# Finer hand-off of the second token tile's residual add before each norm (output projection and dense FFN), with an early Silu table load ahead of the experts

A Trainium2 kernel in raw Bass, reviewed for correctness before it was run.

## The reference

~~~python
import jax
import jax.numpy as jnp
from jax import lax
import numpy as np
D_MODEL = 1024
BATCH = 1
SEQ = 256
DEPTH = 2
MIX_WIDTH = 512
N_BRANCHES = 3
EPS = 1e-6
FOX_HEADS = 4
FOX_HEAD_DIM = 128
FOX_BLOCK = 128
FOX_FORGET_BIAS = 2.0
GLA_HEADS = 4
GLA_DK = 64
GLA_DV = 128
GLA_KDIM = GLA_HEADS * GLA_DK
GLA_RANK = 16
GLA_TAU = 16.0
GLA_CHUNK = 64
RET_HEADS = 4
RET_DK = 128
RET_DV = 128
RET_CHUNK = 64
ROPE_BASE = 10000.0
IN_SPLITS = (MIX_WIDTH, MIX_WIDTH, MIX_WIDTH, FOX_HEADS,
             GLA_KDIM, GLA_KDIM, MIX_WIDTH, GLA_RANK, MIX_WIDTH,
             MIX_WIDTH, MIX_WIDTH, MIX_WIDTH, MIX_WIDTH)
D_IN = sum(IN_SPLITS)
D_FF = 2816
N_EXPERTS = 8
TOP_K = 2
D_FF_EXPERT = 3584
N_DENSE = (DEPTH + 1) // 2
N_MOE = DEPTH // 2
kernel_name = 'fox_gla_retnet_gated_hybrid_moe'
def rmsnorm(x, g):
    xf = x.astype(jnp.float32)
    y = xf * lax.rsqrt(jnp.mean(xf * xf, axis=-1, keepdims=True) + EPS)
    return (y * g.astype(jnp.float32)).astype(x.dtype)
def head_rmsnorm(o):
    return o * lax.rsqrt(jnp.mean(o * o, axis=-1, keepdims=True) + EPS)
def head_groupnorm(o):
    mu = jnp.mean(o, axis=-1, keepdims=True)
    var = jnp.mean(jnp.square(o - mu), axis=-1, keepdims=True)
    return (o - mu) * lax.rsqrt(var + EPS)
def split_heads(t, n):
    b, s, _ = t.shape
    return t.reshape(b, s, n, -1).transpose(0, 2, 1, 3)
def merge_heads(t):
    b, n, s, d = t.shape
    return t.transpose(0, 2, 1, 3).reshape(b, s, n * d)
def to_chunks(t, c):
    b, h, s, d = t.shape
    return t.reshape(b, h, s // c, c, d)
def rotary(t, pos):
    half = t.shape[-1] // 2
    inv_freq = ROPE_BASE ** (-(jnp.arange(half, dtype=jnp.float32) / half))
    ang = pos[:, None] * inv_freq[None, :]
    cos, sin = jnp.cos(ang), jnp.sin(ang)
    t1, t2 = t[..., :half], t[..., half:]
    return jnp.concatenate([t1 * cos - t2 * sin, t1 * sin + t2 * cos], axis=-1)
def fox_attention(q, k, v, log_f):
    s_len = q.shape[2]
    scale = q.shape[-1] ** -0.5
    c = jnp.cumsum(log_f, axis=-1)
    outs = []
    for i in range(s_len // FOX_BLOCK):
        lo = i * FOX_BLOCK
        hi = lo + FOX_BLOCK
        s = jnp.einsum('bhqd,bhkd->bhqk', q[:, :, lo:hi], k[:, :, :hi]).astype(jnp.float32) * scale
        s = s + c[:, :, lo:hi, None] - c[:, :, None, :hi]
        causal = (lo + jnp.arange(FOX_BLOCK))[:, None] >= jnp.arange(hi)[None, :]
        p = jax.nn.softmax(jnp.where(causal, s, -jnp.inf), axis=-1)
        outs.append(jnp.einsum('bhqk,bhkd->bhqd', p.astype(v.dtype), v[:, :, :hi]))
    return jnp.concatenate(outs, axis=2)
def gla_chunked(q, k, v, log_a):
    b_, h_, s_len, dk = q.shape
    dv = v.shape[-1]
    c = GLA_CHUNK
    qc, kc, vc = to_chunks(q, c), to_chunks(k, c), to_chunks(v, c)
    bcum = jnp.cumsum(to_chunks(log_a, c), axis=3)
    q_dec = qc * jnp.exp(bcum)
    k_inv = kc * jnp.exp(-bcum)
    k_end = kc * jnp.exp(bcum[..., -1:, :] - bcum)
    a_end = jnp.exp(bcum[..., -1, :])
    mask = jnp.tril(jnp.ones((c, c), dtype=bool))
    att = jnp.where(mask, jnp.einsum('bhnqd,bhnkd->bhnqk', q_dec, k_inv), 0.0)
    o_intra = jnp.einsum('bhnqk,bhnkv->bhnqv', att, vc)
    def step(state, inp):
        q_i, k_i, v_i, a_i = inp
        o = jnp.einsum('bhqd,bhdv->bhqv', q_i, state)
        state = a_i[..., :, None] * state + jnp.einsum('bhkd,bhkv->bhdv', k_i, v_i)
        return state, o
    xs = (jnp.moveaxis(q_dec, 2, 0), jnp.moveaxis(k_end, 2, 0),
          jnp.moveaxis(vc, 2, 0), jnp.moveaxis(a_end, 2, 0))
    _, o_inter = lax.scan(step, jnp.zeros((b_, h_, dk, dv), jnp.float32), xs)
    o = o_intra + jnp.moveaxis(o_inter, 0, 2)
    return o.reshape(b_, h_, s_len, dv)
def retention_chunked(q, k, v, log_gamma):
    b_, h_, s_len, dk = q.shape
    dv = v.shape[-1]
    c = RET_CHUNK
    qc, kc, vc = to_chunks(q, c), to_chunks(k, c), to_chunks(v, c)
    idx = jnp.arange(c, dtype=jnp.float32)
    diff = idx[:, None] - idx[None, :]
    lg = log_gamma[:, None, None]
    dmat = jnp.where(diff >= 0, jnp.exp(jnp.maximum(diff, 0.0) * lg), 0.0)
    inner = jnp.einsum('bhnqd,bhnkd->bhnqk', qc, kc) * dmat[None, :, None]
    o_intra = jnp.einsum('bhnqk,bhnkv->bhnqv', inner, vc)
    q_dec = qc * jnp.exp((idx + 1.0)[None, :] * log_gamma[:, None])[None, :, None, :, None]
    k_dec = kc * jnp.exp((c - 1.0 - idx)[None, :] * log_gamma[:, None])[None, :, None, :, None]
    chunk_dec = jnp.exp(c * log_gamma)[None, :, None, None]
    def step(state, inp):
        q_i, k_i, v_i = inp
        o = jnp.einsum('bhqd,bhdv->bhqv', q_i, state)
        state = chunk_dec * state + jnp.einsum('bhkd,bhkv->bhdv', k_i, v_i)
        return state, o
    xs = (jnp.moveaxis(q_dec, 2, 0), jnp.moveaxis(k_dec, 2, 0), jnp.moveaxis(vc, 2, 0))
    _, o_inter = lax.scan(step, jnp.zeros((b_, h_, dk, dv), jnp.float32), xs)
    o = o_intra + jnp.moveaxis(o_inter, 0, 2)
    return o.reshape(b_, h_, s_len, dv)
def hybrid_mixer(h, w_in, b_forget, w_gla_a2, b_gla_a, w_gate, w_branch, w_o):
    f32 = jnp.float32
    s_len = h.shape[1]
    proj = h @ w_in
    cuts = np.cumsum(np.array(IN_SPLITS))[:-1].tolist()
    (fq, fk, fv, fz, gq, gk, gv, ga, gr, rq, rk, rv, rg) = jnp.split(proj, cuts, axis=-1)
    log_f = jax.nn.log_sigmoid((fz + b_forget).astype(f32)).transpose(0, 2, 1)
    o_fox = fox_attention(split_heads(fq, FOX_HEADS), split_heads(fk, FOX_HEADS),
                          split_heads(fv, FOX_HEADS), log_f)
    o_fox = merge_heads(o_fox).astype(h.dtype)
    log_a = jax.nn.log_sigmoid((ga @ w_gla_a2 + b_gla_a).astype(f32)) / GLA_TAU
    o_gla = gla_chunked(split_heads(gq.astype(f32), GLA_HEADS) * GLA_DK ** -0.5,
                        split_heads(gk.astype(f32), GLA_HEADS),
                        split_heads(gv.astype(f32), GLA_HEADS),
                        split_heads(log_a, GLA_HEADS))
    o_gla = (merge_heads(head_rmsnorm(o_gla)) * jax.nn.silu(gr.astype(f32))).astype(h.dtype)
    pos = jnp.arange(s_len, dtype=f32)
    log_gamma = jnp.log1p(-jnp.exp2(-5.0 - jnp.arange(RET_HEADS, dtype=f32)))
    r_q = rotary(split_heads(rq.astype(f32), RET_HEADS), pos)
    r_k = rotary(split_heads(rk.astype(f32), RET_HEADS), pos) * RET_DK ** -0.5
    o_ret = retention_chunked(r_q, r_k, split_heads(rv.astype(f32), RET_HEADS), log_gamma)
    o_ret = (merge_heads(head_groupnorm(o_ret)) * jax.nn.silu(rg.astype(f32))).astype(h.dtype)
    merged = None
    for i, o_b in enumerate((o_fox, o_gla, o_ret)):
        gate = jax.nn.sigmoid(h @ w_gate[:, i * D_MODEL:(i + 1) * D_MODEL])
        term = gate * (o_b @ w_branch[i])
        merged = term if merged is None else merged + term
    return merged @ w_o
def swiglu(h, w1, w3, w2):
    return (jax.nn.silu(h @ w1) * (h @ w3)) @ w2
def moe_swiglu(h, router_w, w1, w3, w2):
    logits = (h @ router_w).astype(jnp.float32)
    top_v, top_i = lax.top_k(logits, TOP_K)
    top_w = jax.nn.softmax(top_v, axis=-1)
    combine = jnp.sum(jax.nn.one_hot(top_i, N_EXPERTS, dtype=jnp.float32) * top_w[..., None], axis=-2)
    out = jnp.zeros_like(h)
    for e in range(N_EXPERTS):
        out = out + combine[..., e:e + 1].astype(h.dtype) * swiglu(h, w1[e], w3[e], w2[e])
    return out
def setup_inputs(seed: int = 0) -> dict:
    key = jax.random.key(seed)
    ks = jax.random.split(key, 20)
    f32 = jnp.float32
    def nrm(k, shape, fan_in):
        return jax.random.normal(k, shape, f32) * fan_in ** -0.5
    def gain(k, shape):
        return 1.0 + 0.02 * jax.random.normal(k, shape, f32)
    return {
        'x': jax.random.normal(ks[0], (BATCH, SEQ, D_MODEL), f32),
        'norm1_g': gain(ks[1], (DEPTH, D_MODEL)),
        'w_in': nrm(ks[2], (DEPTH, D_MODEL, D_IN), D_MODEL),
        'b_forget': FOX_FORGET_BIAS + 0.1 * jax.random.normal(ks[3], (DEPTH, FOX_HEADS), f32),
        'w_gla_a2': nrm(ks[4], (DEPTH, GLA_RANK, GLA_KDIM), GLA_RANK),
        'b_gla_a': 0.1 * jax.random.normal(ks[5], (DEPTH, GLA_KDIM), f32),
        'w_gate': nrm(ks[6], (DEPTH, D_MODEL, N_BRANCHES * D_MODEL), D_MODEL),
        'w_branch': nrm(ks[7], (DEPTH, N_BRANCHES, MIX_WIDTH, D_MODEL), MIX_WIDTH),
        'w_o': nrm(ks[8], (DEPTH, D_MODEL, D_MODEL), D_MODEL),
        'norm2_g': gain(ks[9], (DEPTH, D_MODEL)),
        'ffn_w1': nrm(ks[10], (N_DENSE, D_MODEL, D_FF), D_MODEL),
        'ffn_w3': nrm(ks[11], (N_DENSE, D_MODEL, D_FF), D_MODEL),
        'ffn_w2': nrm(ks[12], (N_DENSE, D_FF, D_MODEL), D_FF),
        'router_w': nrm(ks[13], (N_MOE, D_MODEL, N_EXPERTS), D_MODEL),
        'moe_w1': nrm(ks[14], (N_MOE, N_EXPERTS, D_MODEL, D_FF_EXPERT), D_MODEL),
        'moe_w3': nrm(ks[15], (N_MOE, N_EXPERTS, D_MODEL, D_FF_EXPERT), D_MODEL),
        'moe_w2': nrm(ks[16], (N_MOE, N_EXPERTS, D_FF_EXPERT, D_MODEL), D_FF_EXPERT),
        'final_g': gain(ks[17], (D_MODEL,)),
    }
def reference(x, norm1_g, w_in, b_forget, w_gla_a2, b_gla_a, w_gate, w_branch, w_o,
              norm2_g, ffn_w1, ffn_w3, ffn_w2, router_w, moe_w1, moe_w3, moe_w2, final_g):
    for layer in range(DEPTH):
        h = rmsnorm(x, norm1_g[layer])
        x = x + hybrid_mixer(h, w_in[layer], b_forget[layer], w_gla_a2[layer], b_gla_a[layer],
                             w_gate[layer], w_branch[layer], w_o[layer])
        h = rmsnorm(x, norm2_g[layer])
        j = layer // 2
        if layer % 2 == 0:
            x = x + swiglu(h, ffn_w1[j], ffn_w3[j], ffn_w2[j])
        else:
            x = x + moe_swiglu(h, router_w[j], moe_w1[j], moe_w3[j], moe_w2[j])
    return rmsnorm(x, final_g)
_drawn_inputs = setup_inputs
def setup_inputs(seed=0):
    import zlib
    import numpy as np
    out = dict(_drawn_inputs(seed))
    spreads = {}
    factors = {}
    for name, (base, spread) in spreads.items():
        noise = np.random.default_rng([zlib.crc32(name.encode()), seed]).standard_normal(out[name].shape)
        drawn = base * np.exp(spread * noise) if base else spread * noise
        out[name] = jnp.asarray(drawn.astype(out[name].dtype))
    for name, factor in factors.items():
        out[name] = (out[name] * factor).astype(out[name].dtype)
    return out
~~~

## The kernel before

This version passed the check below.

Parts that the change does not touch are left out, as marked.

~~~python
from contextlib import ExitStack
import numpy as np
import concourse.bass as bass
from concourse import mybir
from concourse.alu_op_type import AluOpType as ALU
P = 128
SEQ, D = 256, 1024
NT = SEQ // P
KT_D = D // P
LAYERS = 2
EPS = 1e-6
HEADS, HD = 4, 128
MIX = HEADS * HD
GLA_DK, GLA_RANK, GLA_TAU, CHUNK = 64, 16, 16.0, 64
D_FF, N_EXP, D_FFE = 2816, 8, 3584
GRAN = 2048
NARROW = 64
RAW, RING = 6, 3
FF = 256
N_FF = D_FF // FF
EF = 512
N_EF = D_FFE // EF
KEEP = (11, 6, 8, 4, 15)
MIX_G = 43
FFN_G0 = MIX_G
FFN_G = 3 * N_FF
LAYER_G0 = (0, FFN_G0 + FFN_G)
ROUTER_G = LAYER_G0[1] + MIX_G
MOE_G0 = ROUTER_G + 1
EXP_G = 6 * N_EF
TOTAL_G = MOE_G0 + N_EXP * EXP_G
N_EARLY = 6
EARLY_LOCAL = EXP_G + 1
assert N_EARLY < N_EXP and EARLY_LOCAL % RAW == 1
assert MOE_G0 % 6 == 0 and EXP_G % 6 == 0 and TOTAL_G % 6 == 0
_W = (MIX, MIX, MIX, HEADS, HEADS * GLA_DK, HEADS * GLA_DK, MIX, GLA_RANK, MIX, MIX, MIX, MIX, MIX)
_AT = [sum(_W[:i]) for i in range(len(_W))]
FQ, FK, FV, FZ, GQ, GK, GV, GA, GR, RQ, RK, RV, RG = _AT
D_IN = sum(_W)
CHUNKS = (("rq", RQ), ("rk", RK), ("rv", RV), ("rg", RG), ("fq", FQ), ("fk", FK), ("fv", FV),
          ("gqk", GQ), ("gv", GV), ("gr", GR))
BY_FEATURE = ("fq", "fk", "gqk")
BRANCH_ORDER = (2, 0, 1)
N_GB = 2 * len(BRANCH_ORDER)
# ... lines 45 to 47 left out
READER = ["dve", "dve", "act", "act", "act", "act", "act", "dve", "act", "act"] + ["act", "dve"] * N_GB
AT_TILE = {2: 0, 0: 4, 1: 0}
C_ID, C_STRICT, C_ONES, C_IOTA, C_CAUSAL, C_CHUNK, C_COS = (P * i for i in range(7))
C_SIN = C_COS + NT * 64
C_DECAY = C_SIN + NT * P
C_ALL = C_DECAY + HEADS * SEQ
NEG = -1e30
def hybrid_decoder_kernel(nc, stream, x_in, const_in, gains_in, b_forget, gla_a2, out):
    f32, f32r, i32, u32 = mybir.dt.float32, mybir.dt.float32r, mybir.dt.int32, mybir.dt.uint32
    ACT, AX = mybir.ActivationFunctionType, mybir.AxisListType
    with ExitStack() as ctx:
        def sb(name, shape, dt=f32):
            return ctx.enter_context(nc.sbuf_tensor(name, shape, dt))
        def sem(name):
            return ctx.enter_context(nc.semaphore(name))
# ... lines 63 to 104 left out
        ss = sb("ss", [P, 3, NT])
        spare = sb("spare", [P, 3])
        one = sb("one", [P, 1])
        zeros = sb("zeros", [P, P])
        w_place = sb("w_place", [P, 1])
# ... lines 110 to 134 left out
        pick_w = rot[:, 0, SEQ:512].rearrange("p (t s) -> p t s", t=NT)
        gT_last = [h[:, 4:6, :].rearrange("p k (a s) -> p (k a) s", a=2) for h in hT]
        gT_end = [h[:, 2:4, :].rearrange("p k (a s) -> p (k a) s", a=2) for h in aT]
        put = aT[0][:, 2, :]
        y_part = [h[:, 4:8, :].rearrange("p k s -> p (k s)") for h in aT]
        gain = mix[:, places_o:places_o + D]
        gain_exp = rot[:, :, :].rearrange("p a b -> p (a b)")
        gain_fin = raw[:, 0, 0:D]
        M = [ctx.enter_context(nc.psum_tensor(f"M{i}", [P, 512], f32)) for i in range(4)]
        A = [ctx.enter_context(nc.psum_tensor(f"A{i}", [P, 512], f32)) for i in range(4)]
        loaded = [sem(f"loaded{i}") for i in range(RAW)]
        early_loaded = sem("early_loaded")
        s_in = [sem(f"x_loaded{t}") for t in range(NT)]
        s_ident, s_const, s_tables = sem("identity_loaded"), sem("constants_loaded"), sem("tables_loaded")
        s_gain, s_gain_fin = sem("gain_loaded"), sem("final_gain_loaded")
        hi_done, lo_done, gran_done = sem("hi_done"), sem("lo_done"), sem("gran_done")
        act_read, dve_read = sem("act_read"), sem("dve_read")
        act_own, dve_own = sem("act_own"), sem("dve_own")
        ready0 = sem("dve_ready")
        sumsq, normed, x_turned, hT_hi_done, hT_done = (sem(n) for n in ("sumsq", "normed", "x_turned", "hT_hi_done", "hT_done"))
        zeros_set, one_set, root_in, root_done = sem("zeros_set"), sem("one_set"), sem("root_in"), sem("root_done")
        x_new, tile0_done = sem("x_new"), sem("tile0_done")
        ga_done, z_done, fz_done, fln_done, c_done = (sem(n) for n in ("ga_done", "z_done", "fz_done", "fln_done", "c_done"))
        zln_done, loga_done, cum_done, cq_done, bend_done, exp_done = (
            sem(n) for n in ("zln_done", "loga_done", "cum_done", "cq_done", "bend_done", "exp_done"))
        rotated, rot_turned, rot_read = sem("rotated"), sem("rot_turned"), sem("rot_read")
        ret_scores, ret_att, ret_out = sem("ret_scores"), sem("ret_att"), sem("ret_out")
        val_done, silu_done, fq_done = sem("val_done"), sem("silu_done"), sem("fq_done")
        fox_scores, fox_rows, fox_exp, fox_turned, fox_att, fox_out = (
            sem(n) for n in ("fox_scores", "fox_rows", "fox_exp", "fox_turned", "fox_att", "fox_out"))
        gla_ops, kend_turned, kend_done, kv_done, state_done = (
            sem(n) for n in ("gla_ops", "kend_turned", "kend_done", "kv_done", "state_done"))
        gla_scores, gla_att, gla_out = sem("gla_scores"), sem("gla_att"), sem("gla_out")
        o_done, o_turned, oT_hi_done, oT_done = (sem(n) for n in ("o_done", "o_turned", "oT_hi_done", "oT_done"))
        gate_done, merged = sem("gate_done"), sem("merged")
        m_turned, mT_hi_done, mT_done = sem("m_turned"), sem("mT_hi_done"), sem("mT_done")
        f_silu, f_prod, f_hi, f_lo = (sem(n) for n in ("f_silu", "f_prod", "f_hi", "f_lo"))
        rt_copied, rt_turned, rt_top, rt_exp, rt_picked, rt_ranked, rt_counted, rt_flag = (
            sem(n) for n in ("rt_copied", "rt_turned", "rt_top", "rt_exp", "rt_picked", "rt_ranked", "rt_counted", "rt_flag"))
        e_moved = sem("e_moved")
        e_pick, e_gather, e_xhi, e_xlo = (sem(n) for n in ("e_pick", "e_gather", "e_xhi", "e_xlo"))
        e_silu, e_prod, e_turned, e_hi, e_lo = (sem(n) for n in ("e_silu", "e_prod", "e_turned", "e_hi", "e_lo"))
        e_pickw, e_putw, e_put, e_yhi, e_ylo, e_scatter = (
# ... lines 178 to 270 left out
        def _(act):
# ... lines 272 to 278 left out
            def hi(six, local, loads=None, width=GRAN):
                act.wait_ge(loaded[local % RAW], 16 * ((six if loads is None else loads) + local // RAW + 1))
                if not (isinstance(six, int) and 6 * six + local < RING):
                    act.wait_ge(gran_done, 6 * six + local - RING + 1)
                copy(w_hi[:, local % RING, 0:width], raw[:, local % RAW, 0:width]).then_inc(hi_done, 1)
            def hi_early(six, e):
                act.wait_ge(gran_done, 6 * six + EARLY_LOCAL - RING + 1)
                copy(w_hi[:, EARLY_LOCAL % RING, :], mix[:, bass.ds(e * GRAN, GRAN)]).then_inc(hi_done, 1)
            def squares(t, i):
                for c in range(2):
                    if i == 0:
                        act.wait_ge(s_in[t], 16)
                    else:
                        act.wait_ge(x_new, 4 * (i - 1) + 2 * t + c + 1)
                    half = slice(c * 512, (c + 1) * 512)
                    act.activation(xn[:, t, half], x[:, t, half], ACT.Square, scale=float(D) ** -0.5,
# ... lines 295 to 299 left out
            def before_norm():
                act.wait_ge(one_set, 1)
                act.activation(spare[:, 0:1], one[:, :], ACT.Sqrt)
            def norm(i, following):
                root(ss[:, 1, 0:1], ss[:, 2, 0:1])
                if i:
# ... lines 306 to 321 left out
            def mixers(layer):
                g0 = LAYER_G0[layer]
                for s in range(MIX_G):
                    if 0 < s < MIX_G - 1:
                        act.wait_ge(gran_done, g0 + s)
                    if s == 1:
                        act.wait_ge(s_const, 48)
# ... lines 329 to 346 left out
                    if s in (7, 15, 19):
                        b, chunk = ((0, 2), (1, 6), (0, 8))[(7, 15, 19).index(s)]
                        if b == 0 and s == 19:
                            act.wait_ge(ret_out, layer * HEADS + HEADS)
                        act.wait_ge(fox_out, layer * HEADS) if layer and b else None
                        for t in range(NT):
                            ins = copy(val[b][:, t, :], pair(chunk)[t][:, :])
# ... lines 354 to 365 left out
                    if s in (9, 21):
                        for t in range(NT):
                            ins = act.activation(sgate[:, t, :], pair(3 if s == 9 else 9)[t][:, :], ACT.Silu)
                        ins.then_inc(act_read, 1)
                    if s == 11:
# ... lines 371 to 402 left out
                    if s == 32:
                        for t in range(NT):
                            turn_hi(6 * layer + 4 + t + 1, A[t], aT[0][:, 0:4, t * P:(t + 1) * P])
                    if s >= GATE_S0 + 2 and s < WO_S0 and (s - GATE_S0 - 2) % 3 == 0:
                        j = (s - GATE_S0 - 2) // 3
                        if j or layer:
# ... lines 409 to 426 left out
            def dense():
                g0 = FFN_G0
                def silu(f_expr, pair_no):
                    act.activation(work[:, 0, :], M[2 * pair_no][:, :], ACT.Silu).then_inc(f_silu, 1)
                hi(0, g0 + 2)
                act.wait_ge(gran_done, g0 + 1)
                silu(0, 0)
                hi(0, g0 + 3)
                with act.Fori(0, (N_FF - 1) // 2) as j:
                    for u in range(2):
                        f = 1 + 2 * j + u
                        act.wait_ge(gran_done, 6 * j + g0 + 2 + 3 * u)
                        act.wait_ge(f_prod, f)
                        copy(gT[0], work[:, 1, :].rearrange("p (k s) -> p k s", k=4)).then_inc(f_hi, 1)
                        hi(j, g0 + 4 + 3 * u)
                        act.wait_ge(gran_done, 6 * j + g0 + 3 + 3 * u)
                        silu(f, (1 + u) % 2)
                        hi(j, g0 + 5 + 3 * u)
# ... lines 445 to 449 left out
            def experts(block):
# ... lines 451 to 460 left out
                def silu(done):
                    act.wait_ge(gran_done, done)
                    act.activation(work[:, 0, :], M[0][:, :], ACT.Silu).then_inc(e_silu, 1)
                def split(six_f, local, loads):
                    hi(six_f, local, loads if local % RAW == EARLY_LOCAL % RAW else six_f)
                def round_(six_f, loads, n, product_after, last=False):
                    for u in range(6):
                        if u == 2:
                            silu(6 * six_f + 4 + 2)
                        if u == 5 and last:
                            product_hi(n + 1, gT_last)
                        split(six_f, 6 + u, loads)
                        if u == product_after:
                            product_hi(n)
                def rounds(six, e, loads):
                    n = N_EF * e + N_EF * e0
                    round_(six, loads, n + 1, 1)
                    with act.Fori(2, N_EF - 1) as f:
                        round_(six + f - 1, loads + f - 1, n + f, 0)
                    round_(six + N_EF - 2, loads + N_EF - 2, n + N_EF - 1, 0, last=True)
                def outputs(six, e):
                    act.wait_ge(gran_done, 6 * six + 42)
                    act.wait_ge(e_put, e + 1 + e0)
                    for c in range(2):
                        act.activation(y_part[0][:, c * 512:(c + 1) * 512], A[c][:, :], ACT.Copy,
                                       scale=w_place[:, 0:1]).then_inc(e_yhi, 1)
                if block:
                    split(six0, 0, loads0)
                    split(six0, 1, loads0)
                split(six0, 2, loads0)
                gathered(e0 + 1)
                split(six0, 3, loads0)
                silu(6 * six0 + 2)
                split(six0, 4, loads0)
                split(six0, 5, loads0)
                act.wait_ge(early_loaded, 16 * N_EARLY)
                def expert(e, early):
                    six = N_EF * e + six0
                    loads = (N_EF - 1) * e + loads0 if early else six0 + N_EF * e - N_EARLY * (block + 1)
                    rounds(six, e, loads)
                    split(six, 42, loads)
                    gathered(e + 2 + e0)
                    if early:
                        hi_early(six, e)
                    else:
                        split(six, 43, loads)
                    split(six, 44, loads)
                    outputs(six, e)
                    split(six, 45, loads)
                    silu(6 * six + 44)
                    split(six, 46, loads)
                    split(six, 47, loads)
# ... lines 513 to 527 left out
            mixers(0)
            norm(1, FFN_G0)
            dense()
            norm(2, LAYER_G0[1])
            mixers(1)
            norm(3, ROUTER_G)
            hi(0, ROUTER_G + 2)
            act.wait_ge(gran_done, ROUTER_G + 1)
            copy(lgT[:, :], A[0][0:8, 0:SEQ]).then_inc(rt_copied, 1)
            act.wait_ge(rt_top, 1)
# ... lines 538 to 547 left out
                act.wait_ge(fin_var, t + 1)
                act.activation(ss[:, 2, t:t + 1], ss[:, 1, t:t + 1], ACT.Sqrt).then_inc(fin_root, 1)
        @block.vector
        def _(dve):
            own = [0]
            def link(ins):
                own[0] += 1
                ins.then_inc(dve_own, 1)
                dve.wait_ge(dve_own, own[0])
            def lo(six, local, width=GRAN):
                dve.wait_ge(hi_done, 6 * six + local + 1)
                dve.tensor_tensor(w_lo[:, local % RING, 0:width], raw[:, local % RAW, 0:width],
                                  w_hi[:, local % RING, 0:width].bitcast(f32), ALU.subtract).then_inc(lo_done, 1)
            def lo_early(six, e):
                dve.wait_ge(hi_done, 6 * six + EARLY_LOCAL + 1)
                dve.tensor_tensor(w_lo[:, EARLY_LOCAL % RING, :], mix[:, bass.ds(e * GRAN, GRAN)],
                                  w_hi[:, EARLY_LOCAL % RING, :].bitcast(f32), ALU.subtract).then_inc(lo_done, 1)
            roots = [0]
            def inverse_root(var, n):
                dve.wait_ge(root_done, roots[0])
                link(dve.reciprocal(n, var))
            def add_tile(banks, t):
                for c in range(2):
                    dve.tensor_tensor(x[:, t, c * 512:(c + 1) * 512], banks[c][:, :],
                                      x[:, t, c * 512:(c + 1) * 512], ALU.add).then_inc(x_new, 1)
            def norm_tile(i, t):
                dve.wait_ge(sumsq, 4 * i + 2 * t + 2)
                roots[0] += 1
                dve.scalar_tensor_tensor(out=ss[:, 1, t:t + 1], in0=sq[:, t, 0:1], scalar=EPS, in1=sq[:, t, 1:2],
                                         op0=ALU.add, op1=ALU.add).then_inc(root_in, 1)
                inverse_root(ss[:, 2, t:t + 1], ss[:, 0, t:t + 1])
                dve.wait_ge(s_gain, 16 * (i + 1))
                for c in range(2):
                    half = slice(c * 512, (c + 1) * 512)
                    dve.scalar_tensor_tensor(out=xn[:, t, half], in0=x[:, t, half], scalar=ss[:, 0, t:t + 1],
                                             in1=(gain_exp if i == 3 else gain)[:, half], op0=ALU.mult, op1=ALU.mult).then_inc(normed, 1)
            def norm(i, following, banks1=None):
                norm_tile(i, 0)
                if i:
                    dve.wait_ge(gran_done, (0, FFN_G0, LAYER_G0[1], ROUTER_G)[i])
                    add_tile(banks1, 1)
                norm_tile(i, 1)
                for t in range(NT):
                    if not i and t:
                        lo(0, following, KT_D * NARROW)
                    for a in range(2):
                        dve.wait_ge(hT_hi_done, 4 * i + 2 * t + a + 1)
                        dst = (slice(None), slice(4 * a, 4 * a + 4), slice(t * P, (t + 1) * P))
                        dve.tensor_tensor(hT[1][dst], A[2 * t + a][:, :].rearrange("p (k s) -> p k s", k=4),
                                          hT[0][dst].bitcast(f32), ALU.subtract).then_inc(hT_done, 1)
                if i < 3:
                    lo(0, following + 1)
            def rotate(i, chunk, t):
                src = pair(chunk)[t]
                v = src[:, :].rearrange("p (h u i) -> p h u i", h=HEADS, u=2)
                w1 = work[:, 1, :].rearrange("p (h u i) -> p h u i", h=HEADS, u=2)
                dve.tensor_tensor(work[:, 0, :].rearrange("p (a i) -> p a i", i=64),
                                  src[:, :].rearrange("p (a i) -> p a i", i=64),
                                  cos[:, t:t + 1, :].to_broadcast([P, 8, 64]), ALU.mult)
                for u in range(2):
                    ins = dve.tensor_tensor(w1[:, :, u, :], v[:, :, 1 - u, :],
                                            sin[:, t, u:u + 1, :].to_broadcast([P, HEADS, 64]), ALU.mult)
# ... lines 610 to 613 left out
                if i >= 2:
                    dve.wait_ge(rot_turned, 4 * layer_no[0] + i - 1)
                dve.tensor_tensor(rot[:, t, :], work[:, 0, :], work[:, 1, :], ALU.add).then_inc(rotated, 1)
                dve.wait_ge(rotated, 4 * layer_no[0] + i + 1)
            layer_no = [0]
# ... lines 619 to 623 left out
            def head_stats(result, centred):
# ... lines 625 to 632 left out
                if centred:
                    dve.tensor_scalar(rs[:, 0, :], mv[:, :, 1], EPS, None, ALU.add).then_inc(root_in, 1)
                else:
                    link(dve.tensor_tensor(rs[:, 2, :], mv[:, :, 0], mv[:, :, 0], ALU.mult))
                    dve.scalar_tensor_tensor(out=rs[:, 0, :], in0=mv[:, :, 1], scalar=EPS, in1=rs[:, 2, :],
                                             op0=ALU.add, op1=ALU.add).then_inc(root_in, 1)
            def turn_lo(n, bank, hi_part, dst):
                dve.wait_ge(oT_hi_done, n)
                dve.tensor_tensor(dst, bank[:, :].rearrange("p (h q) -> p h q", h=HEADS), hi_part.bitcast(f32),
                                  ALU.subtract).then_inc(oT_done, 1)
            def mixers(layer):
                g0 = LAYER_G0[layer]
                layer_no[0] = layer
                wo_banks = [[pair(22)[t], pair(23)[t]] for t in range(NT)]
                zf, ef = att[32:36, 0, 0:SEQ], att[32:36, 1, 0:SEQ]
                for s in range(MIX_G):
                    if 0 < s < MIX_G - 1:
                        dve.wait_ge(gran_done, g0 + s)
                    if s == 1:
                        dve.wait_ge(s_const, 48)
                        dve.tensor_scalar(zf, A[0][32:36, 0:SEQ], bf[32:36, layer:layer + 1], None,
                                          ALU.add).then_inc(fz_done, 1)
                    if s == 3:
                        dve.wait_ge(fln_done, layer + 1)
                        link(dve.scalar_tensor_tensor(out=ef, in0=zf, scalar=0.0, in1=ef, op0=ALU.min, op1=ALU.subtract))
                        cT = soft[32:36, 0, 0:SEQ]
                        link(dve.tensor_tensor_scan(cT, ones[32:36, 0:1].to_broadcast([HEADS, SEQ]), ef, 0.0,
                                                    ALU.mult, ALU.add))
                        dve.tensor_scalar(ncT[32:36, :], cT, -1.0, None, ALU.mult).then_inc(c_done, 1)
                    if 3 <= s < 7:
# ... lines 663 to 715 left out
                    if 18 <= s < 18 + HEADS:
# ... lines 717 to 721 left out
                        dve.scalar_tensor_tensor(out=row[:, 0:P], in0=A[2][:, 0:P], scalar=cq[:, h:h + 1], in1=causal,
                                                 op0=ALU.add, op1=ALU.add)
                        dve.tensor_scalar(row[:, P:2 * P], A[2][:, P:2 * P], cq[:, 4 + h:5 + h], None, ALU.add)
                        link(dve.scalar_tensor_tensor(out=row[:, 2 * P:384], in0=A[2][:, 2 * P:384],
                                                      scalar=cq[:, 4 + h:5 + h], in1=causal, op0=ALU.add, op1=ALU.add))
                        dve.tensor_reduce(nmax[:, 0, h:h + 1], row[:, 0:P], AX.X, ALU.max, negate=True)
                        dve.tensor_reduce(nmax[:, 1, h:h + 1], row[:, P:384], AX.X, ALU.max,
# ... lines 729 to 821 left out
                    if s == MIX_G - 1:
                        dve.wait_ge(tile0_done, 2 * layer + 1)
                        add_tile(wo_banks[0], 0)
                    else:
                        lo(0, g0 + s + 2)
                return wo_banks[1]
            def dense():
# ... lines 829 to 837 left out
                lo(0, g0 + 3)
                dve.wait_ge(gran_done, g0 + 2)
                product(1, 0)
                with dve.Fori(0, (N_FF - 1) // 2) as j:
                    for u in range(2):
# ... lines 843 to 845 left out
                        lo(j, g0 + 5 + 3 * u)
                        dve.wait_ge(gran_done, 6 * j + g0 + 4 + 3 * u)
                        dve.wait_ge(f_lo, f)
                        product(f + 1, (1 + u) % 2)
                        lo(j, g0 + 6 + 3 * u)
                product_lo(N_FF, gT_end)
                dve.wait_ge(tile0_done, 2)
                add_tile(A[0:2], 0)
                return A[2:4]
# ... lines 855 to 893 left out
            def experts(block):
# ... lines 895 to 910 left out
                def product(n, done):
                    dve.wait_ge(gran_done, done)
                    dve.wait_ge(e_silu, n)
                    dve.tensor_tensor(work[:, 1, :], M[1][:, :], work[:, 0, :], ALU.mult).then_inc(e_prod, 1)
# ... lines 915 to 949 left out
                if block:
                    dve.tensor_scalar(rank[:, :, :], rank[:, :, :], -float(P), None, ALU.add).then_inc(e_moved, 1)
                    dve.wait_ge(e_moved, 1)
                else:
                    for c in range(2):
                        dve.memset(spare[:, 1 + c:2 + c], 0.0).then_inc(e_added[c], 1)
                pick_matrix(pick, picked, 0).then_inc(e_pick, 1)
                for L in range(2 if not block else 0, 3):
# ... lines 958 to 1008 left out
            dve.memset(zeros[:, :], 0.0).then_inc(zeros_set, 1)
            dve.memset(one[:, :], 1.0).then_inc(one_set, 1)
            for a in (comb, rank, picked):
                dve.memset(a[:, :, :], 0.0)
            link(dve.memset(gaT[:, :], 1.0))
            norm(0, 0)
            norm(1, FFN_G0, mixers(0))
            norm(2, LAYER_G0[1], dense())
            norm(3, ROUTER_G, mixers(1))
            router()
            over = experts(0)
            with dve.If(over > 0):
                experts(1)
            with dve.Else():
                dve.wait_ge(rt_flag, 1)
            dve.memset(spare[:, :], 0.0).then_inc(fin_x, 1)
            link(dve.tensor_tensor_reduce(xn[:, 0, :], x[:, 0, :], x[:, 0, :], 1.0, 0.0, ALU.mult, ALU.add,
                                          ss[:, 0, 0:1]))
            dve.tensor_scalar(ss[:, 1, 0:1], ss[:, 0, 0:1], 1.0 / D, EPS, ALU.mult, ALU.add).then_inc(fin_var, 1)
            dve.wait_ge(fin_sq, 1)
            dve.tensor_scalar(ss[:, 1, 1:2], sq[:, 1, 0:1], EPS, None, ALU.add).then_inc(fin_var, 1)
            dve.wait_ge(s_gain_fin, 16)
            for t in range(NT):
# ... lines 1032 to 1038 left out
        def _(pe):
# ... lines 1040 to 1047 left out
            def arrived(six, local):
                pe.wait_ge(lo_done, 6 * six + local + 1)
            def rows_product(local, banks, source, k0, first, last):
                for t, bank in enumerate(banks):
                    ins = tile_product(local, bank, source, k0, t, first, last)
                ins.then_inc(gran_done, 1)
            def tile_product(local, bank, source, k0, t, first, last):
                for k in range(4):
                    ins = mm3(bank[:, :], both(source, k0 + k, t * P, (t + 1) * P),
                              weights(local, k * 512, (k + 1) * 512), first and k == 0, last and k == 3)
                return ins
            def feature_product(local, banks, half):
                for ft in range(4):
                    for k in range(4):
                        a = k * 512 + ft * P
                        ins = mm3(banks[ft // 2][:, (ft % 2) * SEQ:(ft % 2 + 1) * SEQ], weights(local, a, a + P),
                                  both(hT, 4 * half + k, 0, SEQ), half == 0 and k == 0 and ft % 2 == 0,
                                  half == 1 and k == 3)
                ins.then_inc(gran_done, 1)
            def narrow_product(local):
                for k in range(KT_D):
                    ins = mm3(A[0][0:NARROW, 0:SEQ], weights(local, k * NARROW, (k + 1) * NARROW), both(hT, k, 0, SEQ),
                              k == 0, k == KT_D - 1)
                ins.then_inc(gran_done, 1)
            def keep_clock(n):
                for _ in range(n):
                    pe.matmul(M[0][:, 0:P], zeros[:, :], zeros[:, :], start=True, stop=True)
            def norm(i):
                for t in range(NT):
                    if i and t:
                        keep_clock(KEEP[0])
                    for a in range(2):
# ... lines 1080 to 1092 left out
            def mixers(layer):
                g0 = LAYER_G0[layer]
                for s in range(MIX_G):
                    arrived(0, g0 + s)
# ... lines 1097 to 1099 left out
                    elif s < GATE_S0:
                        chunk, half = (s - 1) // 2, (s - 1) % 2
                        if half == 0 and chunk >= 2:
                            wait_read(pe, layer, chunk - 2)
                        if CHUNKS[chunk][0] in BY_FEATURE:
# ... lines 1105 to 1108 left out
                        j, part = (s - GATE_S0) // 3, (s - GATE_S0) % 3
                        chunk = 10 + 2 * j + (part == 2)
                        if part != 1:
                            wait_read(pe, layer, chunk - 2)
                        if part < 2:
                            rows_product(g0 + s, pair(chunk), hT, 4 * part, part == 0, part == 1)
                        else:
                            b = j // 2
                            pe.wait_ge(oT_done, 6 * layer + 2 * b + 2)
                            rows_product(g0 + s, pair(chunk), aT, AT_TILE[BRANCH_ORDER[b]], True, True)
                    else:
                        half, n = (s - WO_S0) // 2, (s - WO_S0) % 2
                        if half == 0:
                            wait_read(pe, layer, 20 + n)
                        pe.wait_ge(mT_done, 4 * layer + 2 * half + 2)
                        if half == 0:
                            rows_product(g0 + s, pair(22 + n), aT, 4, True, False)
                        elif n == 1:
                            for t in range(NT):
                                for m in range(2):
                                    ins = tile_product(g0 + s - 1 + m, pair(22 + m)[t], aT, 0, t, False, True)
                                    if t:
                                        ins.then_inc(gran_done, 1)
                                if t == 0:
                                    ins.then_inc(tile0_done, 1)
                    if s == 1:
                        pe.wait_ge(s_const, 48)
                        pe.wait_ge(ga_done, layer + 1)
                        for t in range(NT):
                            ins = pe.matmul(A[1][:, t * 256:(t + 1) * 256], gaT[0:GLA_RANK + 1, t * P:(t + 1) * P],
                                            a2[:, layer, :], start=True, stop=True)
                        ins.then_inc(z_done, 1)
                    if 3 <= s < 7:
                        i = s - 3
                        pe.wait_ge(rotated, 4 * layer + i + 1)
                        if i >= 2:
                            pe.wait_ge(rot_read, 4 * layer + i - 1)
                        turn_tokens(rot[:, i % 2, :], A[2 + i % 2]).then_inc(rot_turned, 1)
                    if s == 5:
                        pe.wait_ge(s_tables, 16)
                        pe.wait_ge(loga_done, layer + 1)
                        pe.wait_ge(fz_done, layer + 1)
                        for f in range(2):
                            for t in range(NT):
                                ins = pe.matmul(A[0][:, (2 * f + t) * P:(2 * f + t + 1) * P],
                                                o[:, 1, t * 256 + f * P:t * 256 + (f + 1) * P], chunk_tri,
                                                start=True, stop=True)
# ... lines 1156 to 1272 left out
                        for a in range(2):
                            for k in range(2):
                                for t in range(NT):
                                    at = (4 * h + 2 * a + k) * P
                                    ins = pe.transpose(A[2 * h + a][:, k * SEQ + t * P:k * SEQ + (t + 1) * P],
                                                       xn[:, t, at:at + P], ident)
                        ins.then_inc(m_turned, 1)
            def dense():
                g0 = FFN_G0
                def hidden(six, local, bank):
                    arrived(six, local)
                    for ft in range(2):
                        for k in range(KT_D):
                            a = k * FF + ft * P
                            ins = mm3(bank[:, ft * SEQ:(ft + 1) * SEQ], weights(local, a, a + P), both(hT, k, 0, SEQ),
                                      k == 0 and ft == 0, k == KT_D - 1)
                    ins.then_inc(gran_done, 1)
                def back(six, local, n, first, last):
                    arrived(six, local)
                    pe.wait_ge(f_lo, n)
                    for t in range(NT):
                        for k in range(2):
                            for c in range(2):
                                g = gT_end if last else gT
                                stat = (g[0][:, 2 * k + t, :], g[1][:, 2 * k + t, :])
                                ins = mm3(A[2 * t + c][:, :], stat, weights(local, k * D + c * 512, k * D + (c + 1) * 512),
                                          first and k == 0, last and k == 1)
                        if last and t == 0:
                            ins.then_inc(tile0_done, 1)
                    ins.then_inc(gran_done, 1)
                pe.wait_ge(hT_done, 4 * 2)
                hidden(0, g0, M[0])
                hidden(0, g0 + 1, M[1])
                hidden(0, g0 + 2, M[2])
                hidden(0, g0 + 3, M[3])
                back(0, g0 + 4, 1, True, False)
                pe.wait_ge(f_prod, 1)
                hidden(0, g0 + 5, M[0])
                hidden(0, g0 + 6, M[1])
                back(0, g0 + 7, 2, False, False)
                with pe.Fori(1, (N_FF - 1) // 2) as j:
                    for u in range(2):
                        f = 1 + 2 * j + u
                        m = 2 * ((1 + u) % 2)
# ... lines 1317 to 1321 left out
            def router():
                arrived(0, ROUTER_G)
                pe.wait_ge(hT_done, 4 * 4)
                narrow_product(ROUTER_G)
                pe.wait_ge(rt_copied, 1)
                for t in range(NT):
# ... lines 1328 to 1338 left out
            def experts(block):
# ... lines 1340 to 1354 left out
                def back(six, local, part, first, last, g=gT):
                    arrived(six, local)
                    for k in range(2):
                        for c in range(2):
                            stat = (g[0][:, 2 * part + k, :], g[1][:, 2 * part + k, :])
                            ins = mm3(A[c][:, :], stat, weights(local, k * D + c * 512, k * D + (c + 1) * 512),
                                      first and k == 0, last and k == 1)
                    ins.then_inc(gran_done, 1)
                def round0(six, local, e):
                    for L in range(4):
# ... lines 1365 to 1367 left out
                def round_(six_f, e, f, first):
# ... lines 1369 to 1381 left out
                    back(six_f, 9, 1, False, False)
                def rounds(six, e, following):
                    round_(six, e, 1, True)
                    with pe.Fori(2, N_EF) as f:
                        round_(six + f - 1, e, f, False)
                    if following:
                        pe.wait_ge(e_added[0], e + 1 + e0)
                        gather(e + 2 + e0)
# ... lines 1390 to 1505 left out
def kernel(**inputs):
# ... lines 1507 to 1521 left out
    args = [nc.dram_tensor(name, a.shape, mybir.dt.from_np(a.dtype), kind="ExternalInput").ap()
            for name, a in arrays.items()]
    out = nc.dram_tensor("out", (P, NT, D), mybir.dt.float32, kind="ExternalOutput").ap()
# ... lines 1525 to 1528 left out
~~~

## The change

The residual add of token tile 1 used to wait until both 512-column halves of the preceding product were finished. The change splits it: a new semaphore `left_done` lets the Vector engine add the left half while the Tensor engine still accumulates the right half, and the dense back product is reordered so that each bank's matmuls are contiguous. The output projection now posts its last two granules with one increment on its last matmul. A dummy Silu activation before the first gather pulls the activation table load off the critical path of the experts.

~~~diff
--- before.py
+++ after.py
@@ -152,9 +152,9 @@
         act_own, dve_own = sem("act_own"), sem("dve_own")
         ready0 = sem("dve_ready")
         sumsq, normed, x_turned, hT_hi_done, hT_done = (sem(n) for n in ("sumsq", "normed", "x_turned", "hT_hi_done", "hT_done"))
         zeros_set, one_set, root_in, root_done = sem("zeros_set"), sem("one_set"), sem("root_in"), sem("root_done")
-        x_new, tile0_done = sem("x_new"), sem("tile0_done")
+        x_new, tile0_done, left_done = sem("x_new"), sem("tile0_done"), sem("left_done")
         ga_done, z_done, fz_done, fln_done, c_done = (sem(n) for n in ("ga_done", "z_done", "fz_done", "fln_done", "c_done"))
         zln_done, loga_done, cum_done, cq_done, bend_done, exp_done = (
             sem(n) for n in ("zln_done", "loga_done", "cum_done", "cq_done", "bend_done", "exp_done"))
         rotated, rot_turned, rot_read = sem("rotated"), sem("rot_turned"), sem("rot_read")
@@ -487,8 +487,9 @@
                 if block:
                     split(six0, 0, loads0)
                     split(six0, 1, loads0)
                 split(six0, 2, loads0)
+                act.activation(spare[:, 0:1], one[:, :], ACT.Silu)
                 gathered(e0 + 1)
                 split(six0, 3, loads0)
                 silu(6 * six0 + 2)
                 split(six0, 4, loads0)
@@ -565,12 +566,14 @@
             roots = [0]
             def inverse_root(var, n):
                 dve.wait_ge(root_done, roots[0])
                 link(dve.reciprocal(n, var))
+            def add_half(banks, t, c):
+                dve.tensor_tensor(x[:, t, c * 512:(c + 1) * 512], banks[c][:, :],
+                                  x[:, t, c * 512:(c + 1) * 512], ALU.add).then_inc(x_new, 1)
             def add_tile(banks, t):
                 for c in range(2):
-                    dve.tensor_tensor(x[:, t, c * 512:(c + 1) * 512], banks[c][:, :],
-                                      x[:, t, c * 512:(c + 1) * 512], ALU.add).then_inc(x_new, 1)
+                    add_half(banks, t, c)
             def norm_tile(i, t):
                 dve.wait_ge(sumsq, 4 * i + 2 * t + 2)
                 roots[0] += 1
                 dve.scalar_tensor_tensor(out=ss[:, 1, t:t + 1], in0=sq[:, t, 0:1], scalar=EPS, in1=sq[:, t, 1:2],
@@ -583,10 +586,12 @@
                                              in1=(gain_exp if i == 3 else gain)[:, half], op0=ALU.mult, op1=ALU.mult).then_inc(normed, 1)
             def norm(i, following, banks1=None):
                 norm_tile(i, 0)
                 if i:
-                    dve.wait_ge(gran_done, (0, FFN_G0, LAYER_G0[1], ROUTER_G)[i])
-                    add_tile(banks1, 1)
+                    dve.wait_ge(left_done, i)
+                    add_half(banks1, 1, 0)
+                    dve.wait_ge(gran_done, following)
+                    add_half(banks1, 1, 1)
                 norm_tile(i, 1)
                 for t in range(NT):
                     if not i and t:
                         lo(0, following, KT_D * NARROW)
@@ -1126,12 +1131,13 @@
                         elif n == 1:
                             for t in range(NT):
                                 for m in range(2):
                                     ins = tile_product(g0 + s - 1 + m, pair(22 + m)[t], aT, 0, t, False, True)
-                                    if t:
-                                        ins.then_inc(gran_done, 1)
+                                    if t == 1 and m == 0:
+                                        ins.then_inc(left_done, 1)
                                 if t == 0:
                                     ins.then_inc(tile0_done, 1)
+                            ins.then_inc(gran_done, 2)
                     if s == 1:
                         pe.wait_ge(s_const, 48)
                         pe.wait_ge(ga_done, layer + 1)
                         for t in range(NT):
@@ -1290,10 +1296,10 @@
                 def back(six, local, n, first, last):
                     arrived(six, local)
                     pe.wait_ge(f_lo, n)
                     for t in range(NT):
-                        for k in range(2):
-                            for c in range(2):
+                        for c in range(2):
+                            for k in range(2):
                                 g = gT_end if last else gT
                                 stat = (g[0][:, 2 * k + t, :], g[1][:, 2 * k + t, :])
                                 ins = mm3(A[2 * t + c][:, :], stat, weights(local, k * D + c * 512, k * D + (c + 1) * 512),
                                           first and k == 0, last and k == 1)
~~~

## The check

The check is the build for the chip, then a run in the instruction-level simulator with its race detector on. The run must end, and the outputs must be finite and agree with the reference within bounds. The ways it can end:

A. it passes
B. a data race: two accesses to the same memory (SBUF, PSUM or DRAM) that nothing orders, a PSUM bank conflict among them
C. a semaphore race: a wait that different increments can meet, or an increment or clear that is not ordered with a wait and can change what the wait sees
D. deadlock or hang: instructions wait on each other for ever, whether the build finds the cycle, the simulator stops, or the run times out
E. NaN or inf turns up in an output or on the way
F. wrong values: finite, but they differ from the reference by more than the check allows
G. a read of memory that was never written or still holds another tile's data, or an access out of bounds
H. the build refuses the kernel: no space, an operand or instruction that the hardware rules do not allow, or a check of the builder such as low-precision accumulation
I. the chip stops the program with an error

## The review, before the run

**`left_done`, the new semaphore.** The only waiter is the Vector engine's `norm`: `dve.wait_ge(left_done, i)`, reached for i = 1, 2 and 3. The only increment in the diff is in the Tensor engine's `mixers`: `if t == 1 and m == 0: ins.then_inc(left_done, 1)`. It sits in the `elif n == 1` branch with half 1, so it runs once per call, at the last s.

The program order is `mixers(0)`, norm 1, `dense()`, norm 2, `mixers(1)`, norm 3. The counts follow:
- Norm 1 needs 1, and `mixers(0)` gives 1. It passes.
- Norm 2 needs 2. `dense()` must supply the second increment, but its `back` only has `if last and t == 0: ins.then_inc(tile0_done, 1)` and `ins.then_inc(gran_done, 1)`. The diff swaps the `c` and `k` loops there and adds no increment. The value stays 1.
- Norm 3 needs 3, and the whole program supplies only 2.

The semaphore is new, so no omitted unchanged line can raise it.

**Can `mixers(1)` supply the missing count?** The Vector engine runs `norm_tile(2, 0)` and then stops at `left_done >= 2`. It therefore never issues the tile 1 adds, so `x_new` stays short and the Scalar engine's `squares(1, 2)` waits. `norm_tile(2, 1)` never posts `normed` for tile 1.

The Tensor engine can turn tile 0 and run `keep_clock`. It cannot turn tile 1, whose normalised rows do not exist, and so it never enters `mixers(1)`, where the next `left_done` increment sits. Even without the tile 1 turn, the first granule of layer 1 needs the complete `hT`. The cycle is closed: Vector waits on Tensor, and Tensor waits on Vector.

**`gran_done` by 2.** Before, the two tile 1 products each posted 1; now the last one posts 2. The total per layer is still 43. `following` equals the old tuple: 43 for norm 1, `LAYER_G0[1]` for norm 2, `ROUTER_G` for norm 3. Slot reuse for granule 44 needs `gran_done >= 42`. That arrives slightly later, but nothing the Tensor engine needs before it depends on that granule. An increment of 2 on a compute instruction is a small build risk.

**PSUM in norm 1.** `add_half(banks1, 1, 0)` reads `pair(22)[1]` while the Tensor engine writes `pair(23)[1]`. `wo_banks` treats these as separate accumulators, each a full 512-column fp32 bank. The increment is on the final matmul of the left product, so the read is ordered after it. The right half still waits for `gran_done`.

**Dense loop order.** Each bank `A[2 * t + c]` still sees k = 0 and then k = 1. Start is on `first and k == 0`, stop on `last and k == 1`. Weight slices and stationary tiles are indexed as before, so the sums are unchanged.

**`x_new`.** There are still four increments per norm in the order t, c, which matches the Scalar engine's `4 * (i - 1) + 2 * t + c + 1`.

**Dummy Silu.** It writes `spare[:, 0:1]` from `one`, which `before_norm` already waited for through `one_set`. The Vector memsets in `experts(0)` touch columns 1 and 2 only. The final memset of all of `spare` comes after the expert handshakes. No value is consumed.

**Uninitialised reads, shapes and dtypes.** No new buffers or shapes appear.

The place that deserves the least trust is `dve.wait_ge(left_done, i)` in `norm` for i = 2, against the increments in the dense `back`. The run should stop after the dense FFN with the Vector engine holding at 2 and the semaphore at 1.

Chances: A 2%, B 2%, C 2%, D 90%, E 0%, F 1%, G 0%, H 3%, I 0%.

Forecast: D.

## The result

The version deadlocked.

~~~text
DeadlockException: Deadlock detected!
simulate(): machine quiescent with 53 timeline(s) still parked — deadlock:
  core 0 I-1073: parked on DeviceAcquire { device: Engine { engine: Activation, component: WAIT_STAGE }, role: OTHER, parts: DeviceParts { mask: 65535, mode: 0 } }
  core 0 I-1073: parked on SemWait { wait: SyncWait { sync_type: semaphore, id: 131, ant_name: Some("x_new"), wait_mode: sem_ge_imm, wait_value: Some(7), wait_reg: None }, receive_overhead_ns: 8 }
  core 0 I-1075: parked on DeviceAcquire { device: Engine { engine: Activation, component: WAIT_STAGE }, role: OTHER, parts: DeviceParts { mask: 65535, mode: 0 } }
  core 0 I-1077: parked on DeviceAcquire { device: Engine { engine: Activation, component: WAIT_STAGE }, role: OTHER, parts: DeviceParts { mask: 65535, mode: 0 } }
  core 0 I-1079: parked on DeviceAcquire { device: Engine { engine: Activation, component: WAIT_STAGE }, role: OTHER, parts: DeviceParts { mask: 65535, mode: 0 } }
  core 0 I-1081: parked on DeviceAcquire { device: Engine { engine: Activation, component: WAIT_STAGE }, role: OTHER, parts: DeviceParts { mask: 65535, mode: 0 } }
  core 0 I-1083: parked on DeviceAcquire { device: Engine { engine: Activation, component: WAIT_STAGE }, role: OTHER, parts: DeviceParts { mask: 65535, mode: 0 } }
  core 0 I-1085: parked on DeviceAcquire { device: Engine { engine: Activation, component: WAIT_STAGE }, role: OTHER, parts: DeviceParts { mask: 65535, mode: 0 } }
  core 0 I-1087: parked on DeviceAcquire { device: Engine { engine: Activation, component: WAIT_STAGE }, role: OTHER, parts: DeviceParts { mask: 65535, mode: 0 } }
  core 0 I-2930: parked on SemWait { wait: SyncWait { sync_type: semaphore, id: 133, ant_name: Some("left_done"), wait_mode: sem_ge_imm, wait_value: Some(2), wait_reg: None }, receive_overhead_ns: 7 }
  core 0 I-2932: parked on DeviceAcquire { device: Engine { engine: DVE, component: WAIT_STAGE }, role: OTHER, parts: DeviceParts { mask: 65535, mode: 0 } }
  core 0 I-2934: parked on DeviceAcquire { device: Engine { engine: DVE, component: WAIT_STAGE }, role: OTHER, parts: DeviceParts { mask: 65535, mode: 0 } }
  core 0 I-2936: parked on DeviceAcquire { device: Engine { engine: DVE, component: WAIT_STAGE }, role: OTHER, parts: DeviceParts { mask: 65535, mode: 0 } }
  core 0 I-2938: parked on DeviceAcquire { device: Engine { engine: DVE, component: WAIT_STAGE }, role: OTHER, parts: DeviceParts { mask: 65535, mode: 0 } }
[cut]
~~~

## The repair

A later version passed the same check. Against the failing version:

~~~diff
--- before.py
+++ after.py
@@ -581,19 +581,22 @@
                 inverse_root(ss[:, 2, t:t + 1], ss[:, 0, t:t + 1])
                 dve.wait_ge(s_gain, 16 * (i + 1))
                 for c in range(2):
                     half = slice(c * 512, (c + 1) * 512)
                     dve.scalar_tensor_tensor(out=xn[:, t, half], in0=x[:, t, half], scalar=ss[:, 0, t:t + 1],
                                              in1=(gain_exp if i == 3 else gain)[:, half], op0=ALU.mult, op1=ALU.mult).then_inc(normed, 1)
             def norm(i, following, banks1=None):
                 norm_tile(i, 0)
                 if i:
-                    dve.wait_ge(left_done, i)
+                    if i == 2:
+                        dve.wait_ge(left_done, 1)
+                    else:
+                        dve.wait_ge(gran_done, following - 1)
                     add_half(banks1, 1, 0)
                     dve.wait_ge(gran_done, following)
                     add_half(banks1, 1, 1)
                 norm_tile(i, 1)
                 for t in range(NT):
                     if not i and t:
                         lo(0, following, KT_D * NARROW)
                     for a in range(2):
                         dve.wait_ge(hT_hi_done, 4 * i + 2 * t + a + 1)
@@ -1126,23 +1129,22 @@
                         if half == 0:
                             wait_read(pe, layer, 20 + n)
                         pe.wait_ge(mT_done, 4 * layer + 2 * half + 2)
                         if half == 0:
                             rows_product(g0 + s, pair(22 + n), aT, 4, True, False)
                         elif n == 1:
                             for t in range(NT):
                                 for m in range(2):
                                     ins = tile_product(g0 + s - 1 + m, pair(22 + m)[t], aT, 0, t, False, True)
-                                    if t == 1 and m == 0:
-                                        ins.then_inc(left_done, 1)
+                                    if t:
+                                        ins.then_inc(gran_done, 1)
                                 if t == 0:
                                     ins.then_inc(tile0_done, 1)
-                            ins.then_inc(gran_done, 2)
                     if s == 1:
                         pe.wait_ge(s_const, 48)
                         pe.wait_ge(ga_done, layer + 1)
                         for t in range(NT):
                             ins = pe.matmul(A[1][:, t * 256:(t + 1) * 256], gaT[0:GLA_RANK + 1, t * P:(t + 1) * P],
                                             a2[:, layer, :], start=True, stop=True)
                         ins.then_inc(z_done, 1)
                     if 3 <= s < 7:
                         i = s - 3
@@ -1297,18 +1299,20 @@
                     arrived(six, local)
                     pe.wait_ge(f_lo, n)
                     for t in range(NT):
                         for c in range(2):
                             for k in range(2):
                                 g = gT_end if last else gT
                                 stat = (g[0][:, 2 * k + t, :], g[1][:, 2 * k + t, :])
                                 ins = mm3(A[2 * t + c][:, :], stat, weights(local, k * D + c * 512, k * D + (c + 1) * 512),
                                           first and k == 0, last and k == 1)
+                            if last and t == 1 and c == 0:
+                                ins.then_inc(left_done, 1)
                         if last and t == 0:
                             ins.then_inc(tile0_done, 1)
                     ins.then_inc(gran_done, 1)
                 pe.wait_ge(hT_done, 4 * 2)
                 hidden(0, g0, M[0])
                 hidden(0, g0 + 1, M[1])
                 hidden(0, g0 + 2, M[2])
                 hidden(0, g0 + 3, M[3])
                 back(0, g0 + 4, 1, True, False)
~~~

## Which parts matter

Each of these was run through the same check:

- only the part of the repair at lines 590 to 590 (from `dve.wait_ge(left_done, i)`) of the failing version: failed with a data race ("PsumBankConflict: PSUM bank conflict (core 0): DVE READ(A2) and the earlier PE WRITE(A2) both use PSUM bank 6, partitions 0-31, and nothing orders them: the earlier instruction is PE instruction #2722 and engine DVE is only synchronized with PE instructions through #2716. Two engines may not access one 2048-byte PSUM bank within the same 32-partition quadrant at the same time, reads included and whether or not their bytes overlap (here partitions 0-127 on PE and 0-127 on DVE): the bank is one single-ported RAM per partition and the hardware does not arbi")
- only the part of the repair at lines 1135 to 1139 (from `if t == 1 and m == 0:`) of the failing version: deadlocked, as before
- only the part of the repair at lines 1306 to 1306 (from `if last and t == 0:`) of the failing version: passed the check

## Why

`left_done` is raised fewer times than it is waited for. `norm` on the Vector engine runs `dve.wait_ge(left_done, i)` for i = 1, 2 and 3. The only increment is in the Tensor engine's `mixers`, under `if t == 1 and m == 0:`, and it fires once per call. `mixers` is called twice, before norm 1 and before norm 3. Between them `dense()` supplies the product that norm 2 adds, and its `back` posts only `tile0_done` and `gran_done`. So the supply is 1, 1, 2 against demands of 1, 2, 3.

**Code order.** On the Vector engine, `dense()` is emitted first. Then `norm(2, LAYER_G0[1], …)` runs `norm_tile(2, 0)` and the wait for 2. After the wait come the two tile 1 adds, `norm_tile(2, 1)`, the low parts of `hT`, and `lo(0, following + 1)`. With `LAYER_G0[1]` = 43 + 33 = 76, that last call prepares granule 77 and brings `lo_done` to 78.

On the Tensor engine, the second `left_done` increment lies in the last step of `mixers(1)`, s = 42. Long before it, at s = 1, `arrived(0, g0 + s)` waits for `lo_done` ≥ 78. So the Vector engine waits for an increment that the Tensor engine can reach only after work placed behind the Vector engine's own wait.

**The message fits.** I-2930 waits for `left_done` ≥ 2, which is i = 2. I-1073 on the Activation engine waits for `x_new` ≥ 7. From `4 * (i - 1) + 2 * t + c + 1`, only i = 2, t = 1, c = 0 gives 7. Norm 1 leaves `x_new` at 4 and tile 0 after the dense product makes it 6. The seventh is the add behind the blocked wait. The other Activation and DVE entries shown queue for the wait stage.

**The repair.** The cure is the increment in `back`, `if last and t == 1 and c == 0:` followed by `ins.then_inc(left_done, 1)`. Alone it passed. The counts become 1, 2, 3, and norm 2's increment sits on the last matmul into `A[2]`, the bank that `add_half(banks1, 1, 0)` reads. It supplies the missing order; it does not merely quiet the check.

The part at line 590 alone moves norms 1 and 3 to `gran_done` and lowers norm 2's threshold to 1, which `mixers(0)` has already met. The wait then orders nothing, and the run failed with a PSUM bank conflict between the Vector read and the Tensor write of A2. That run shows the wait guards real data, so it must not simply be relaxed.

The part at lines 1135 to 1139 alone removes the `mixers` increments and deadlocked. By the count it would stop already at norm 1, but that run's message is not shown.

In the full repair these two parts form another numbering. Norms 1 and 3 wait on `gran_done` at `following - 1`, which the restored single increments make meaningful (41, 42, 43 in layer 0). Norm 2 is the sole user of `left_done`. They are not needed for the cure, but the lowered threshold depends on removing the `mixers` increments. Lines 590 and 1306 together without that removal would leave norm 2's wait already met (not run).

The passing run with only the `back` increment kept the dummy Silu, the swapped `c` and `k` loops and `gran_done` raised by 2. None of them is at fault.

**Not settled.** The message does not print the value of `left_done`, and it is cut before showing where the Tensor engine stands. Both are inferred from the code.

## On a chip

A chip would hang too: the missing increment is a property of the program, and the Trainium skill's page "Debugging Trainium Hangs" names an unsatisfiable semaphore wait as a cause of hangs, which end as an execution timeout. This rests on that page and on the counts in the code; no run on a chip is shown.

## The review in hindsight

The review found the fault and chose the right letter. The deciding step was listing each wait value beside the increments available by then: "Norm 2 needs 2. `dense()` must supply the second increment", and then reading `back` and finding none. It also closed the escape that `mixers(1)` might supply the count later, and it predicted the stop at 2 with `x_new` short, as the tool reported.

Its argument that the Tensor engine cannot reach `mixers(1)` leans on the Tensor engine's `norm` and on the need of layer 1's first granule for the complete `hT`; the code for both is partly left out above. A firmer proof stands in printed lines: `lo(0, following + 1)` follows the wait on the Vector engine, and `arrived(0, g0 + s)` at s = 1 needs it.

The build risk seen in an increment of 2 on a compute instruction did not come true in this check, since the passing run with only the `back` increment kept it. The Trainium skill's page "Trainium Kernel Development and Optimization" gives 1 as the step of compute semaphores, and no run on a chip is shown, so the reservation stands there.

## What to carry to other kernels

When a helper that is called several times starts to wait on a new semaphore, list every call with its wait value and, beside it, the producer that must have posted by then. Here three calls were fed by two kinds of producer, and only one kind was given the increment. Do not mend such a hang by lowering the wait alone: the run with only the part at line 590, which lowered norm 2's threshold, became a PSUM bank conflict, because an earlier increment had already met it. Put the increment on the last instruction that writes the data being read, and in PSUM check also that no other engine touches the same bank and quadrant during the read.
